# A change to a kernel

A Trainium2 kernel in raw Bass. Each change is traced through the code before it is run; then its result is given, and at the end why.

## The inputs

From the reference program:

~~~python
D_MODEL = 1024
BATCH = 1
SEQ = 128
DEPTH = 2
DEC_BATCH = 1
DEC_SEQ = 256
PAST_LEN = 128
GRID_W = 64
GROUP_W = D_MODEL // 4
HEAD_DIM = 64
MIX_W = 4 * GROUP_W
CONV_W = GROUP_W
MLA_HEADS = GROUP_W // HEAD_DIM
MLA_NOPE = HEAD_DIM
MLA_ROPE = HEAD_DIM // 2
MLA_V = HEAD_DIM
Q_LORA = D_MODEL // 4
KV_LORA = D_MODEL // 8
RET_HEADS = GROUP_W // HEAD_DIM
RET_DK = HEAD_DIM
RET_DV = HEAD_DIM
RET_CHUNK = 64
POOL_WINDOWS = (2, 4, 8, 16)
POOL_GROUPS = 4
POOL_CH = GROUP_W // POOL_GROUPS
PEER_HEADS = 8
PEER_N_KEYS = 128
PEER_EXPERTS = PEER_N_KEYS * PEER_N_KEYS
PEER_TOPK = 16
PEER_QDIM = 128
PEER_HALF = PEER_QDIM // 2
ROPE_BASE = 10000.0
AXIS_PAIRS = MLA_ROPE // 4
Q_BLOCK = 128
TOKEN_BLOCK = 128
EPS = 1e-6
OFF_MLA = 3 * CONV_W
OFF_RET = OFF_MLA + Q_LORA + KV_LORA + MLA_ROPE
OFF_POOL = OFF_RET + 4 * GROUP_W
IN_COLS = OFF_POOL + GROUP_W
kernel_name = 'hybrid_diffusion_prefix_step'
~~~

The reference program's inputs, by name, type and shape:

~~~text
x_prompt: float32 [1, 128, 1024]
x_sample: float32 [1, 256, 1024]
cache_mla_ckv: float32 [1, 2, 128, 128]
cache_mla_krope: float32 [1, 2, 128, 32]
state_ret: float32 [1, 2, 2, 4, 64, 64]
c: float32 [1, 1024]
c_ctx: float32 [1024]
w_mod: float32 [2, 1024, 6144]
b_mod: float32 [2, 6144]
norm1: float32 [2, 1024]
norm2: float32 [2, 1024]
w_in: float32 [2, 1024, 2464]
conv_w: float32 [2, 3, 256]
mla_q_norm: float32 [2, 256]
mla_w_uq: float32 [2, 256, 4, 96]
mla_kv_norm: float32 [2, 128]
mla_w_uk: float32 [2, 128, 4, 64]
mla_w_uv: float32 [2, 128, 4, 64]
ret_decay_logit: float32 [2, 2, 4]
pool_w: float32 [2, 4, 64, 64]
pool_scale: float32 [2, 256]
w_out: float32 [2, 1024, 1024]
peer_w_q: float32 [2, 1024, 1024]
peer_subkeys: float32 [2, 8, 2, 128, 64]
peer_u: float32 [2, 16384, 1024]
peer_v: float32 [2, 16384, 1024]
norm_f: float32 [1024]
~~~

## The kernel

This version passes the check below. Parts that the changes do not touch are left out, as marked.

~~~python
from contextlib import ExitStack
import numpy as np
import concourse.bass as bass
from concourse import mybir
F32 = mybir.dt.float32
U32 = mybir.dt.uint32
ALU = mybir.AluOpType
ACT = mybir.ActivationFunctionType
AX = mybir.AxisListType.X
P = 128
D = 1024
DC = D // P
DEPTH = 2
SEQ = 128
DEC = 256
PAST = 128
GROUP_W = D // 4
HD = 64
HEADS = GROUP_W // HD
ROPE = HD // 2
QK = HD + ROPE
Q_LORA = D // 4
KV_LORA = D // 8
# ... lines 24 to 28 left out
OFF_MLA = 3 * GROUP_W
OFF_RET = OFF_MLA + Q_LORA + KV_LORA + ROPE
OFF_POOL = OFF_RET + 4 * GROUP_W
LAT = Q_LORA + KV_LORA + ROPE
# ... lines 33 to 45 left out
TILES = [[0], [1, 2], [3], [4, 5]]
STREAM = [0, 1, 0, 1]
LAYER = [0, 0, 1, 1]
M_OF = [0, 1, 1, 2, 3, 3]
XBUF = [0, 1, 2, 0, 1, 2]
PROJ = [[0], [1, 2], [4, 3], [5]]
POS = [0, 0, 1, 1, 0, 1]
# ... lines 53 to 58 stand in the diff
        return [(1, [("vec",)])]
    if kind in ("logs", "rms"):
        return [(1, [])]
    if kind == "modrow":
        return [(7, [("modrow", *a)])]
# ... lines 64 to 72 left out
        got = [(4, []), (3, [("xnT", *a, b) for b in range(2)])]
# ... lines 74 to 77 left out
        return [(3.3, [])] * 10 + [(2.9, [])] + [(2.4, [])] * 10 + [(1.9, [])] + [(2.9, [])] * 6 + [(1.6, [])]
    if kind == "gatey":
        return [(2, [("gate", 2, a[0], b) for b in range(2)])]
    if kind == "finish":
        return [(4, [])] + ([(4, [])] if a[0] >= 3 else [])
# ... lines 83 to 94 stand in the diff
        for t in ts:
            got += [(3, [("q", t)]), (2, [("qT", t)])]
        got += [(4, [("kT", m, h) for h in range(HEADS)]), (2, [("v", m, k) for k in range(nk_of(m))])]
        for t in ts:
            got += [(5, [("sc", t, h) for h in range(HEADS)]), (4, [])]
            got += [(2, [("pT", t, 2 * p), ("pT", t, 2 * p + 1), ("o", t, p)]) for p in range(2)]
        return got
    if kind == "conv":
        return [(4, [])]
    if kind == "ret":
        got = [(1, [("inn", m, 0, i) for i in range(nt)])]
        for h in range(HEADS):
            got.append((2, [("inn", m, h + 1, i) for i in range(nt) if h + 1 < HEADS] + [("oh", m, h)]))
        got += [(1, []), (2, [("st", m)])] if STREAM[m] == 0 else []
        for t in ts:
# ... lines 110 to 113 left out
    if kind == "out":
        return [(4, [("gate", 1, m, b) for b in range(2)])] + [(8, [("mix", t, b)]) for b in range(2) for t in ts]
    assert kind == "q"
    return [(1.7 * nt, [("qp", m, h)]) for h in range(PEER_H)]
def loads(stage):
    kind, *a = stage
    got = [(w, 0.0) for w, _ in beats(stage)]
# ... lines 121 to 130 left out
        got[0] = (0.0, 2.4)
    elif kind == "finish":
        got = [(0.0, 4.2)] + [(0.0, 3.5)] * (n - 1)
    elif kind == "out":
        got = [got[0]] + [(w, 1.4) for w, _ in got[1:]]
    elif kind in ("mla", "conv", "ret"):
        ts, nt, s = TILES[a[0]], len(TILES[a[0]]), STREAM[a[0]]
        if kind == "conv":
            return [(0.0, 2.7 if nt == 1 else 4.5)]
        if kind == "mla":
            for i in range(nt):
                got[i] = (0.0, 2.3 if s else 1.5)
                got[2 * nt + 2 * i] = (1.5, 1.8 if s else 0.5)
                got[4 * nt + 2 + 4 * i] = (1.5, 2.0)
                got[4 * nt + 2 + 4 * i + 1] = (0.0, 2.0)
        else:
            inner, outer = 0.45 * nt, 0.85 * nt if s else 0.2
# ... lines 148 to 153 left out
            for i in range(nt):
                got[n - 2 * nt + 2 * i] = (0.0, 3.5)
    if kind in ("ln", "mla", "ret"):
        got = [(p + HANDOVER_US, v + HANDOVER_US) for p, v in got]
# ... lines 158 to 160 left out
def weight_blocks(stage):
    kind, *a = stage
    if kind == "modrow":
        yield ("w_mod", a[0], [(512 * a[1], 512)], ("modrow", *a))
    elif kind == "in":
# ... lines 166 to 174 stand in the diff
            yield ("w_out", LAYER[a[0]], [(512 * b, 512)], ("mix", TILES[a[0]][-1], b))
    elif kind == "q":
        for b in range(2):
            yield ("peer_w_q", LAYER[a[0]], [(512 * b, 512)], ("qp", a[0], 4 * b + 3))
def announced(stage):
# ... lines 180 to 182 left out
    elif kind == "logs":
        yield from [("abs_logit", 0), ("log1p", 0), ("decay_log", 0)]
# ... lines 185 to 190 left out
    elif kind == "decay":
        yield from (("decay_arg", (a[0], h)) for h in range(HEADS))
        yield from (("decay_exp", (a[0], h)) for h in range(HEADS))
        yield from (("decay_col", (a[0], i)) for i in range(2 * HEADS))
# ... lines 195 to 198 left out
    elif kind == "ln":
# ... lines 200 to 203 left out
        yield ("hT", tuple(a))
        if a[0] == 2:
            yield from (("h2", (a[1], b)) for b in range(2))
    elif kind == "in":
        m = a[0]
        yield ("za", m)
        yield ("rqk", m)
        for t in PROJ[m]:
# ... lines 212 to 217 stand in the diff
            yield ("ctxT", m)
        for t in TILES[m]:
            yield ("sumsq", ("mla", t))
            yield ("std", ("mla", t))
# ... lines 222 to 227 left out
            yield from (("pT", (t, h)) for h in range(HEADS))
            yield from (("y_mla", (t, p)) for p in range(2))
        yield from (("kT", (m, h)) for h in range(HEADS))
        yield from (("v", (m, k)) for k in range(nk_of(m)))
    elif kind == "conv":
        yield ("y_conv", a[0])
    elif kind == "ret":
        m = a[0]
        if STREAM[m] == 0:
# ... lines 237 to 247 left out
    elif kind == "out":
        yield from (("gate", (a[0], b)) for b in range(2))
        yield from (("mixed", t) for t in TILES[a[0]])
    elif kind == "q":
        yield from (("qp", (a[0], h)) for h in range(PEER_H))
    elif kind == "score":
        yield from (("scores", (a[0], b)) for b in range(4))
    elif kind == "topk":
        yield from [("gate_arg", a[0]), ("gate_exp", a[0]), ("picked", a[0])]
# ... lines 257 to 265 left out
def mixers(m):
    return [("mla", m), ("conv", m), ("ret", m), ("pool", m)]
# ... lines 268 to 274 left out
        total, n, at, got = sum(w for w, _ in main), len(side), 0, []
# ... lines 276 to 297 left out
        got = []
# ... lines 299 to 336 left out
for _n in range(len(M_OF) * PICKS):
# ... lines 338 to 350 left out
        for key in beats(what)[i][1]:
# ... lines 352 to 358 left out
    blocks.sort(key=lambda b: bank[b[3]][1] * ring + bank[b[3]][0])
    return ring, order, bank, blocks, value
def hybrid_step(nc, a, c, outs):
    y_prompt, y_sample, new_ckv, new_krope, new_state = outs
    RING, ORDER, BANK, BLOCKS, VALUE = plan()
    WSLOTS = 2
    block_at = {}
    for n, (what, layer, cols, last) in enumerate(BLOCKS):
        block_at[what, layer, last] = n
    landed_at, per_slot = [], [0] * WSLOTS
    for n, (_, _, cols, _) in enumerate(BLOCKS):
        per_slot[n % WSLOTS] += 16 * len(cols)
        landed_at.append(per_slot[n % WSLOTS])
    with ExitStack() as ctx:
        def sb(name, shape, dt=F32):
            return ctx.enter_context(nc.sbuf_tensor(name, shape, dt))
        def sem(name):
            return ctx.enter_context(nc.semaphore(name))
        ident = sb("ident", [P, P])
# ... lines 378 to 384 left out
        cond = sb("cond", [P, 2 * DC + 30])
# ... lines 386 to 389 left out
        w_ukv = sb("w_ukv", [P, 2, GROUP_W])
# ... lines 391 to 396 left out
        moda = sb("moda", [P, DEPTH, 2, 2, DC])
# ... lines 398 to 401 left out
        hT = sb("hT", [P, DC, DEC])
        yT = hT
        xn = sb("xn", [P, D])
        wring = sb("wring", [P, WSLOTS, DC, 512])
        mrow = sb("mrow", [P, 2, 512])
        za = sb("za", [P, 6, DEC])
        normf = za[:, 0:4, :].rearrange("p f n -> p (f n)")
        rqk = sb("rqk", [P, 4, DEC])
        zm = sb("zm", [P, 2, LAT])
        zp = sb("zp", [P, 2, GROUP_W])
        rv = sb("rv", [P, 2, 2, GROUP_W])
        scratch = sb("scratch", [P, 6144])
        at = [0]
        def part(n):
            at[0] += n
            return scratch[:, at[0] - n:at[0]]
        lat = part(2 * 384).rearrange("p (i n) -> p i n", i=2)
        q_tok = part(384)
        qlT = part(512).rearrange("p (k n) -> p k n", k=2)
        ckvT = part(384)
        qT = part(1024).rearrange("p (h n) -> p h n", h=4)
        kT = part(4 * 384).rearrange("p (h n) -> p h n", h=4)
        gate_row = scratch[:, at[0] - 4 * 384:at[0] - 4 * 384 + D]
        vtok = part(768).rearrange("p (k n) -> p k n", k=3)
        pooled = part(512).rearrange("p (b n) -> p b n", b=2)
        rk = part(256)
        assert at[0] <= 6144, at[0]
        at[0] = 0
        s_sb = part(2048)
        cand = part(2048)
        tv = part(256).rearrange("p (n k) -> p n k", k=TOPK)
        ti = part(256).bitcast(U32).rearrange("p (n k) -> p n k", k=TOPK)
        tif = part(256).rearrange("p (n k) -> p n k", k=TOPK)
        cv = part(128).rearrange("p (n k) -> p n k", k=TOPK)
        sel = part(128).bitcast(U32).rearrange("p (n k) -> p n k", k=TOPK)
        sel2 = part(256).bitcast(U32).rearrange("p (q n) -> p q n", q=2)
        self_ = part(256).rearrange("p (q n) -> p q n", q=2)
        e12 = part(256).rearrange("p (q n) -> p q n", q=2)
        assert at[0] <= 6144, at[0]
        rel = s_sb[:, 1024:1024 + 6 * P].rearrange("p (r n) -> p r n", r=2)
        vec_rows = scratch[0:96, 0:2 * P].rearrange("p (r n) -> p r n", r=2)
# ... lines 443 to 448 stand in the diff
        inn = sb("inn", [P, 2, 2, DEC])
        o_tok = sb("o_tok", [P, 2, GROUP_W])
        state_out = inn[0:HD, 0, :, :].rearrange("p i n -> p (i n)")
        eidx = sb("eidx", [P, 2, PICKS], U32)
# ... lines 453 to 461 left out
        psum = [ctx.enter_context(nc.psum_tensor(f"bank{i}", [P, 512], F32)) for i in range(RING)]
        ysum = ctx.enter_context(nc.psum_tensor("ysum", [P, 2, 512], F32))
        bank_filled = [sem(f"bank_filled{i}") for i in range(RING)]
        bank_free = [sem(f"bank_free{i}") for i in range(RING)]
# ... lines 466 to 474 left out
        zm_ready = sem("zm_ready")
# ... lines 476 to 479 left out
        sumsq_ready = sem("sumsq_ready")
        std_ready = sem("std_ready")
        xn_ready = sem("xn_ready")
        hT_ready = sem("hT_ready")
# ... lines 484 to 489 stand in the diff
        qtok_ready = sem("qtok_ready")
        qT_ready = sem("qT_ready")
        row_max_ready = sem("row_max_ready")
        probs_ready = sem("probs_ready")
# ... lines 494 to 540 left out
        def slot(*key):
            return BANK[key][0]
        def use(*key):
            return BANK[key][1] + 1
        def nth(name, key):
            return VALUE[name, key]
# ... lines 547 to 557 left out
        def tok(m, t):
            return TILES[m].index(t), slice(P * POS[t], P * POS[t] + P)
        def span(tiles):
            return slice(P * POS[tiles[0]], P * POS[tiles[0]] + P * len(tiles))
# ... lines 562 to 592 left out
        def _(sp):
# ... lines 594 to 596 left out
            def weight(n):
                what, layer, cc, last = BLOCKS[n]
# ... lines 599 to 601 left out
                for c0, w in cc:
                    sp.dma_start(wring[:, n % WSLOTS, :, off:off + w],
                                 a[what][layer].rearrange("(k p) n -> p k n", p=P)[:, :, c0:c0 + w])\
                      .then_inc(w_landed[n % WSLOTS], 16)
                    off += w
            sp.dma_start(ident[:, :], c["ident"]).then_inc(ident_landed, 16)
# ... lines 608 to 612 left out
            for dst, src in SMALL:
                sp.dma_start(dst, src).then_inc(small_landed, 16)
            for i in range(2):
                sp.dma_start(x[:, 1 + i, :], a["x_sample"][0, P * i:P * i + P, :]).then_inc(x_landed[1 + i], 16)
            def layer_constants(l):
                for dst, src in layer_loads(l):
                    sp.dma_start(dst, src).then_inc(layer_landed, 16)
# ... lines 620 to 623 left out
            for stage, i, *_ in ORDER:
                if stage == "groups" or i:
                    continue
                if stage == ("keys", 1):
                    sp.wait_ge(picked_ready, nth("picked", 2))
                    sp.wait_ge(mixed_ready, nth("mixed", TILES[1][-1]))
# ... lines 630 to 633 left out
                for what, layer, _, last in weight_blocks(stage):
                    while n <= block_at[what, layer, last]:
# ... lines 636 to 638 left out
        def _(pe):
            def weights(what, layer, last):
                n = block_at[what, layer, last]
                pe.wait_ge(w_landed[n % WSLOTS], landed_at[n])
                return wring[:, n % WSLOTS, :, :]
            def start(_):
# ... lines 645 to 648 left out
                pe.transpose(ps[:, 0:VC], vec_rows[0:VC, 0, :], ident[0:VC, 0:VC])
                pe.transpose(ps[:, VC:VC + 96], vec_rows[0:96, 1, :], ident[0:96, 0:96]).then_inc(bank_filled[slot("vec")], 1)
                pe.wait_ge(cond_ready, nth("cond", 0))
            def modrow(l, j):
                key = ("modrow", l, j)
                w = weights("w_mod", l, key)
                pe.wait_ge(bank_free[slot(*key)], use(*key))
                ps = psum[slot(*key)]
                for k in range(DC):
# ... lines 658 to 669 left out
            def keys(l):
# ... lines 671 to 673 left out
                for b in range(2):
                    pe.wait_ge(bank_free[slot("sk", l, b)], use("sk", l, b))
                    ps = psum[slot("sk", l, b)]
                    for i in range(4):
                        h = 4 * b + i
                        mm = pe.transpose(ps[:, P * i:P * i + P], cand[:, P * h:P * h + P], ident[:, :])
                    mm.then_inc(bank_filled[slot("sk", l, b)], 1)
            def ln(which, t):
                i, cc = tok(M_OF[t], t)
                yield
                pe.wait_ge(xn_ready, nth("xn", (which, t)))
                for b in range(2):
# ... lines 686 to 688 left out
                    for k in range(4):
                        mm = pe.transpose(ps[:, P * k:P * k + P], xn[:, P * (4 * b + k):P * (4 * b + k) + P], ident[:, :])
                    mm.then_inc(bank_filled[slot(*key)], 1)
                yield
                if which == 2:
                    pe.wait_ge(hT_ready, nth("hT", (which, t)))
                    for b in range(2):
                        key = ("h2tok", t, b)
                        pe.wait_ge(bank_free[slot(*key)], use(*key))
                        ps = psum[slot(*key)]
                        for k in range(4):
                            mm = pe.transpose(ps[:, P * k:P * k + P], hT[:, 4 * b + k, cc], ident[:, :])
# ... lines 701 to 749 stand in the diff
                for t in TILES[m]:
                    yield
                for t in TILES[m]:
                    i, cc = tok(m, t)
                    if s == 1 and i == 0:
                        pe.wait_ge(bank_free[slot("ctxT", m)], use("ctxT", m))
                        ps = psum[slot("ctxT", m)]
                        pe.transpose(ps[:, 0:P], ctx_ckv[:, :], ident[:, :]).then_inc(bank_filled[slot("ctxT", m)], 1)
# ... lines 758 to 760 left out
                    for k in range(3):
                        mm = pe.transpose(ps[:, P * k:P * k + P], lat[:, i, P * k:P * k + P], ident[:, :])
                    mm.then_inc(bank_filled[slot("latT", t)], 1)
                    yield
                for t in TILES[m]:
                    i, cc = tok(m, t)
# ... lines 767 to 769 left out
                    for k in range(2):
                        mm = pe.matmul(ps[:, 0:HEADS * QK], qlT[:, k, cc], w_uq[:, k, :], start=(k == 0), stop=(k == 1))
# ... lines 772 to 776 left out
                    for h in range(HEADS):
                        mm = pe.transpose(ps[0:QK, P * h:P * h + P], q_tok[:, QK * h:QK * h + QK], ident[:, :])
# ... lines 779 to 782 left out
                for h in range(HEADS):
# ... lines 784 to 786 left out
                    for k in range(nk):
                        if s == 0:
                            kr = zm[:, POS[TILES[m][0]], Q_LORA + KV_LORA:LAT]
                        else:
                            kr = ctx_kr[:, :] if k == 0 else krr[:, k - 1, :]
                        mm = pe.matmul(ps[HD:QK, P * k:P * k + P], kr, ident[:, :], start=True, stop=True)
                    mm.then_inc(bank_filled[slot("kT", m, h)], 1)
                yield
                for k in range(nk):
                    pe.wait_ge(bank_free[slot("v", m, k)], use("v", m, k))
                    ps = psum[slot("v", m, k)]
                    pe.matmul(ps[:, 0:GROUP_W], ckvT[:, P * k:P * k + P], w_ukv[:, 1, :],
# ... lines 799 to 801 left out
                for t in TILES[m]:
                    _, cc = tok(m, t)
                    pe.wait_ge(qT_ready, nth("qT", t))
                    for h in range(HEADS):
# ... lines 806 to 808 left out
                        pe.matmul(ps[:, 0:P * nk], qT[0:QK, h, cc], kT[0:QK, h, 0:P * nk],
# ... lines 810 to 813 left out
                    for h in range(HEADS):
                        pe.wait_ge(bank_free[slot("pT", t, h)], use("pT", t, h))
                        ps = psum[slot("pT", t, h)]
                        for k in range(nk):
                            mm = pe.transpose(ps[:, P * k:P * k + P], probs[:, h, P * k:P * k + P], ident[:, :])
# ... lines 819 to 829 left out
            def ret(m):
                l, s, nt = LAYER[m], STREAM[m], len(TILES[m])
                T = P * nt
                pe.wait_ge(rqk_ready, nth("rqk", m))
                def inner(h):
                    q, g = h // 2, HD * (h % 2)
                    for i in range(nt):
                        pe.wait_ge(bank_free[slot("inn", m, h, i)], use("inn", m, h, i))
                        ps = psum[slot("inn", m, h, i)]
                        pe.matmul(ps[:, 0:T], rqk[g:g + HD, 2 + q, span([TILES[m][i]])],
                                                          rqk[g:g + HD, q, span(TILES[m])], start=True, stop=True).then_inc(bank_filled[slot("inn", m, h, i)], 1)
                inner(0)
                yield
                for h in range(HEADS):
# ... lines 844 to 846 left out
                    for i in range(nt):
                        pe.wait_ge(bank_free[slot("inn", m, h, i)], use("inn", m, h, i) + 1)
                        pe.wait_ge(rvg_ready, nth("rvg", TILES[m][i]))
                    pe.wait_ge(bank_free[slot("oh", m, h)], use("oh", m, h))
                    ps = psum[slot("oh", m, h)]
                    for j in range(nt):
                        for i in range(nt):
                            mm = pe.matmul(ps[:, 192 * j:192 * j + HD], inn[:, h % 2, i, P * j:P * j + P],
                                           rv[:, POS[TILES[m][i]], 0, HD * h:HD * h + HD], start=(i == 0), stop=(i == nt - 1))
                        if s == 1:
                            mm = pe.matmul(ps[:, 192 * j + HD:192 * j + 3 * HD], rqk[g:g + HD, q, P * j:P * j + P],
# ... lines 858 to 860 left out
                if s == 0:
# ... lines 862 to 865 left out
                    for r in range(2):
                        for h in range(HEADS):
                            o = HD * (HEADS * r + h)
                            mm = pe.matmul(ps[0:HD, o:o + HD], xn[:, 512 + o:512 + o + HD], rv[:, POS[TILES[m][0]], 0, HD * h:HD * h + HD],
# ... lines 870 to 882 left out
            def pool_(m):
                l, s, nt = LAYER[m], STREAM[m], len(TILES[m])
                T = P * nt
                for t in TILES[m]:
                    pe.wait_ge(zp_ready, nth("zp", t))
                for b in range(2):
                    pe.wait_ge(bank_free[slot("pl", m, b)], use("pl", m, b))
                    ps = psum[slot("pl", m, b)]
                    for g in range(2):
                        n = 2 * b + g
                        half = slice(HD * g, HD * g + HD)
                        for i in range(nt):
                            mm = pe.matmul(ps[half, P * i:P * i + P], zp[:, POS[TILES[m][i]], HD * n:HD * n + HD], band[:, s + i, n, :],
                                           start=True, stop=True)
                            if s == 1:
                                c0 = P - 8 if i == 0 else P
# ... lines 899 to 921 left out
            def out(m):
# ... lines 923 to 926 left out
                for b in range(2):
                    w = weights("w_out", LAYER[m], ("mix", TILES[m][-1], b))
                    for t in TILES[m]:
                        _, cc = tok(m, t)
# ... lines 931 to 938 left out
            def query(m):
                T = P * len(TILES[m])
                for t in TILES[m]:
                    pe.wait_ge(hT_ready, nth("hT", (2, t)))
# ... lines 943 to 952 left out
            def score(t):
                m = M_OF[t]
                _, cc = tok(m, t)
                pe.wait_ge(sk_ready, nth("sk", LAYER[m]))
# ... lines 957 to 1020 left out
        def _(act):
            def std(key, *parts):
                act.wait_ge(sumsq_ready, nth("sumsq", key))
                for dst, src, n in parts:
                    ins = act.activation(dst, src, ACT.Sqrt, scale=1.0 / n, bias=EPS)
                ins.then_inc(std_ready, 1)
            def start(_):
                act.wait_ge(bank_filled[slot("vec")], use("vec"))
                act.activation(cols[:, :], psum[slot("vec")][:, 0:VC + 96], ACT.Copy)\
# ... lines 1030 to 1032 left out
                act.activation(cond[:, 0:2 * DC].rearrange("p (k s) -> p s k", s=2), cols[:, 0:16].rearrange("p (s k) -> p s k", s=2), ACT.Silu)\
# ... lines 1034 to 1040 left out
            def modrow(l, j):
# ... lines 1042 to 1046 left out
                act.activation(mrow[:, j % 2, :], psum[slot("modrow", l, j)][:, :], ACT.Copy)\
                   .then_inc(bank_free[slot("modrow", l, j)], 1)
                act.wait_ge(bank_free[slot("modrow", l, j)], use("modrow", l, j) + 1)
                act.sem_inc(mrow_ready, 1)
            def keys(l):
                for b in range(2):
                    act.wait_ge(bank_filled[slot("sk", l, b)], use("sk", l, b))
                    act.activation(skT[:, 4 * b:4 * b + 4, :].rearrange("p h n -> p (h n)"), psum[slot("sk", l, b)][:, 0:512], ACT.Copy)\
                       .then_inc(bank_free[slot("sk", l, b)], 1)
                    act.wait_ge(bank_free[slot("sk", l, b)], use("sk", l, b) + 1)
                act.sem_inc(sk_ready, 1)
# ... lines 1058 to 1067 left out
            def ln(which, t):
                m = M_OF[t]
                l, s = LAYER[m], STREAM[m]
                _, cc = tok(m, t)
                if early(which, t):
                    act.wait_ge(bank_filled[slot("xnT", 2, 0, 1)], use("xnT", 2, 0, 1))
                    act.wait_ge(rms_ready, nth("rms", t))
                    act.activation(xn[:, :], x[:, XBUF[t], :], ACT.Copy, scale=stat[:, 47 + t:48 + t]).then_inc(xn_ready, 1)
# ... lines 1076 to 1079 left out
                for b in range(2):
# ... lines 1081 to 1083 left out
                    for k in range(4):
                        f = 4 * b + k
                        ins = act.activation(hT[:, f, cc], ps[:, P * k:P * k + P], ACT.Identity,
# ... lines 1087 to 1091 left out
                act.sem_inc(hT_ready, 1)
                yield
                if which == 2:
                    for b in range(2):
                        act.wait_ge(bank_filled[slot("h2tok", t, b)], use("h2tok", t, b))
                        act.activation(h2[:, XBUF[t], 512 * b:512 * b + 512], psum[slot("h2tok", t, b)][:, 0:512], ACT.Copy)\
                           .then_inc(bank_free[slot("h2tok", t, b)], 1)
                        act.wait_ge(bank_free[slot("h2tok", t, b)], use("h2tok", t, b) + 1)
# ... lines 1100 to 1150 stand in the diff
                act.wait_ge(bank_filled[slot("rvg", TILES[m][-1])], use("rvg", TILES[m][-1]))
                for t in TILES[m]:
                    std(("mla", t), (stat[:, 18:19], stat[:, 16:17], Q_LORA), (stat[:, 19:20], stat[:, 17:18], KV_LORA))
                    yield
                if s == 1:
                    act.wait_ge(bank_filled[slot("ctxT", m)], use("ctxT", m))
                    act.activation(ckvT[:, 0:P], psum[slot("ctxT", m)][:, 0:P], ACT.Copy)\
                       .then_inc(bank_free[slot("ctxT", m)], 1)
                    act.wait_ge(bank_free[slot("ctxT", m)], use("ctxT", m) + 1)
                    act.sem_inc(ctxT_ready, 1)
                for t in TILES[m]:
                    i, cc = tok(m, t)
                    if s == 0:
                        act.wait_ge(lat_ready, nth("lat", t))
                        act.dma_start(new_ckv[0, l], lat[:, 0, Q_LORA:Q_LORA + KV_LORA]).then_inc(cache_stored, 16)
                        act.dma_start(new_krope[0, l], zm[:, POS[t], Q_LORA + KV_LORA:LAT]).then_inc(cache_stored, 16)
                    act.wait_ge(bank_filled[slot("latT", t)], use("latT", t))
                    ps = psum[slot("latT", t)]
                    for k in range(2):
                        act.activation(qlT[:, k, cc], ps[:, P * k:P * k + P], ACT.Identity,
                                       scale=cols[:, QNORM + 2 * l + k:QNORM + 2 * l + k + 1])
                    k0 = P * (i + nk - len(TILES[m]))
                    act.activation(ckvT[:, k0:k0 + P], ps[:, 2 * P:3 * P], ACT.Copy).then_inc(bank_free[slot("latT", t)], 1)
                    act.wait_ge(bank_free[slot("latT", t)], use("latT", t) + 1)
                    act.sem_inc(latT_ready, 1)
                    yield
                for t in TILES[m]:
                    _, cc = tok(m, t)
                    yield
                    act.wait_ge(bank_filled[slot("qT", t)], use("qT", t))
                    act.activation(qT[0:QK, :, cc], psum[slot("qT", t)][0:QK, 0:512], ACT.Copy)\
                       .then_inc(bank_free[slot("qT", t)], 1)
                    act.wait_ge(bank_free[slot("qT", t)], use("qT", t) + 1)
                    act.sem_inc(qT_ready, 1)
                    yield
                for h in range(HEADS):
                    act.wait_ge(bank_filled[slot("kT", m, h)], use("kT", m, h))
                    act.activation(kT[0:QK, h, 0:P * nk], psum[slot("kT", m, h)][0:QK, 0:P * nk], ACT.Copy)\
                       .then_inc(bank_free[slot("kT", m, h)], 1)
                    act.wait_ge(bank_free[slot("kT", m, h)], use("kT", m, h) + 1)
                    act.sem_inc(kT_ready, 1)
                yield
                for k in range(nk):
                    act.wait_ge(bank_filled[slot("v", m, k)], use("v", m, k))
                    act.activation(vtok[:, k, :], psum[slot("v", m, k)][:, 0:GROUP_W], ACT.Copy)\
                       .then_inc(bank_free[slot("v", m, k)], 1)
                    act.wait_ge(bank_free[slot("v", m, k)], use("v", m, k) + 1)
                    act.sem_inc(v_ready, 1)
                yield
                for t in TILES[m]:
                    _, cc = tok(m, t)
# ... lines 1202 to 1212 left out
                    for h in range(HEADS):
# ... lines 1214 to 1216 left out
                        act.activation(pT[:, h % 2, 0:P * nk], psum[slot("pT", t, h)][:, 0:P * nk], ACT.Copy)\
                           .then_inc(bank_free[slot("pT", t, h)], 1)
                        act.wait_ge(bank_free[slot("pT", t, h)], use("pT", t, h) + 1)
                        act.sem_inc(pT_ready, 1)
                        if h % 2:
                            act.wait_ge(bank_filled[slot("o", t, h // 2)], use("o", t, h // 2))
                            act.activation(yT[:, 2 + h // 2, cc], psum[slot("o", t, h // 2)][:, 0:P], ACT.Copy)\
                               .then_inc(bank_free[slot("o", t, h // 2)], 1)
                            act.wait_ge(bank_free[slot("o", t, h // 2)], use("o", t, h // 2) + 1)
                            act.sem_inc(y_mla_ready, 1)
                            yield
            def ret(m):
                for h in range(HEADS + 1):
                    yield
                if STREAM[m] == 0:
# ... lines 1232 to 1235 left out
                    act.activation(state_out[:, :], psum[slot("st", m)][0:HD, 0:512], ACT.Copy)\
                       .then_inc(bank_free[slot("st", m)], 1)
                    act.wait_ge(bank_free[slot("st", m)], use("st", m) + 1)
                    act.sem_inc(state_ready, 1)
                    act.dma_start(new_state[0, LAYER[m]].rearrange("r h k v -> k (r h) v"),
                                  state_out[:, :].rearrange("k (n v) -> k n v", v=HD)).then_inc(state_stored, 16)
                    yield
                for t in TILES[m]:
                    _, cc = tok(m, t)
# ... lines 1245 to 1249 left out
                    act.activation(yT[:, 4:6, cc], ps[:, 0:2 * P].rearrange("p (k n) -> p k n", k=2), ACT.Copy)\
                       .then_inc(bank_free[slot(*key)], 1)
                    act.wait_ge(bank_free[slot(*key)], use(*key) + 1)
                    act.sem_inc(y_ret_ready, 1)
                    yield
            def pool_(m):
                T = P * len(TILES[m])
                l = LAYER[m]
                for b in range(2):
                    act.wait_ge(bank_filled[slot("pl", m, b)], use("pl", m, b))
                    act.activation(pooled[:, b, 0:T], psum[slot("pl", m, b)][:, 0:T], ACT.Copy)\
                       .then_inc(bank_free[slot("pl", m, b)], 1)
                    act.wait_ge(bank_free[slot("pl", m, b)], use("pl", m, b) + 1)
                    act.sem_inc(pooled_ready, 1)
                yield
                for b in range(2):
                    act.wait_ge(bank_filled[slot("plo", m, b)], use("plo", m, b))
                    act.activation(yT[:, 6 + b, span(TILES[m])], psum[slot("plo", m, b)][:, 0:T], ACT.Identity, scale=cols[:, POOLS + 2 * l + b:POOLS + 2 * l + b + 1])\
                       .then_inc(bank_free[slot("plo", m, b)], 1)
                    act.wait_ge(bank_free[slot("plo", m, b)], use("plo", m, b) + 1)
                    act.sem_inc(y_pool_ready, 1)
                yield
            def out(m):
                for b in range(2):
# ... lines 1274 to 1277 left out
                    act.sem_inc(gate_ready, 1)
# ... lines 1279 to 1282 left out
            def query(m):
                T = P * len(TILES[m])
                for h in range(PEER_H):
# ... lines 1286 to 1289 left out
                    act.sem_inc(qp_ready, 1)
                    yield
            def score(t):
                if t:
                    act.wait_ge(picked_ready, nth("picked", t - 1))
                if STREAM[M_OF[t]] == 0:
                    act.wait_ge(cache_stored, 32 * (LAYER[M_OF[t]] + 1))
                for b in range(4):
# ... lines 1298 to 1301 left out
                    act.sem_inc(scores_ready, 1)
# ... lines 1303 to 1309 left out
            def finish(t):
                yield
                if t >= 3:
                    std(("final", t), (stat[:, 1:2], stat[:, 0:1], D))
                    act.wait_ge(final_ready, nth("final", t))
                    dst = y_prompt[0] if t == 3 else y_sample[0, P * (t - 4):P * (t - 4) + P, :]
                    act.dma_start(dst, xn[:, :]).then_inc(y_stored, 16)
                    yield
            def groups(t, lo, hi):
                def group(i):
                    act.wait_ge(u_free, PICKS * t + G * i + G)
                    act.activation(act_dot[:, :], dot[:, :], ACT.Gelu_apprx_tanh).then_inc(gelu_done, 1)
                    for r in range(G):
# ... lines 1323 to 1329 left out
                        act.activation(diag[:, (n - 1) % DIAGS, :], ident[:, :], ACT.Copy, scale=coef[:, i % 2, r:r + 1]).then_inc(diag_built, 1)
# ... lines 1331 to 1374 left out
        def _(dve):
# ... lines 1376 to 1379 left out
            def rstd(dst, key):
                dve.sem_inc(sumsq_ready, 1)
                dve.wait_ge(std_ready, nth("std", key))
                dve.reciprocal(dst, dst).then_inc(dve_done, counted())
                dve.wait_ge(dve_done, steps[0])
            def start(_):
                for b in range(RING):
                    dve.sem_inc(bank_free[b], 1)
                dve.memset(cond[:, :], 0.0).then_inc(cond_padded, 1)
                dve.wait_ge(ident_landed, 16)
                dve.tensor_reduce(pair_sum[:, :], ident[:, :].rearrange("p (g r) -> p r g", g=4)[:, 0:2, :], AX, ALU.add).then_inc(pair_sum_ready, 1)
# ... lines 1391 to 1417 left out
            def decay_(l):
# ... lines 1419 to 1426 left out
                for h in range(HEADS):
# ... lines 1428 to 1431 left out
                    dve.scalar_tensor_tensor(out=mid, in0=ident[:, :], scalar=K_SCALE, in1=mid, op0=ALU.mult, op1=ALU.add).then_inc(dve_done, counted())
                    dve.wait_ge(dve_done, steps[0])
                dve.wait_ge(decay_col_ready, nth("decay_col", (l, 7)))
            def rms(t):
# ... lines 1436 to 1440 left out
                dve.sem_inc(rms_ready, 1)
            def ln(which, t):
# ... lines 1443 to 1453 left out
                dve.wait_ge(xn_ready, nth("xn", (which, t)))
                yield
                dve.wait_ge(bank_filled[slot("xnT", which, t, 1)], use("xnT", which, t, 1))
                yield
# ... lines 1458 to 1472 stand in the diff
                    return cs[:, i, k, :].unsqueeze(1).to_broadcast([P, heads, ROPE])
                dve.tensor_tensor(tmp, src, table(0), ALU.mult).then_inc(dve_done, counted())
                dve.wait_ge(dve_done, steps[0])
                hs = tmp2[:, 0:heads * ROPE].rearrange("p (h a o e) -> p h a o e", h=heads, a=2, o=2)
# ... lines 1477 to 1482 left out
                return dve.tensor_tensor(dst, tmp, tmp2[:, 0:heads * ROPE].rearrange("p (h n) -> p h n", h=heads), ALU.add)
            tmp1, tmp2 = xn[:, 0:256], xn[:, 256:512]
            def mla(m):
                l, s, nk = LAYER[m], STREAM[m], nk_of(m)
                for t in TILES[m]:
                    i, _ = tok(m, t)
                    z = zm[:, POS[t], :]
                    if m == 1 and i == 0:
                        dve.wait_ge(bank_filled[slot("xnT", 1, t + 1, 1)], use("xnT", 1, t + 1, 1))
                    dve.wait_ge(zm_ready, nth("zm", t))
# ... lines 1493 to 1500 left out
                    if s == 1:
                        rope(krr[:, i:i + 1, :], z[:, Q_LORA + KV_LORA:LAT].unsqueeze(1), i, 1,
# ... lines 1503 to 1510 left out
                for t in TILES[m]:
# ... lines 1512 to 1522 left out
                    dve.sem_inc(qtok_ready, 1)
# ... lines 1524 to 1545 left out
            def conv(m):
                T = P * len(TILES[m])
                l = LAYER[m]
                dve.wait_ge(za_ready, nth("za", m))
                dve.wait_ge(bank_filled[slot("rvg", TILES[m][-1])], use("rvg", TILES[m][-1]))
                u, acc = xn[:, 0:T], xn[:, 256:256 + T]
                for f in range(2):
# ... lines 1553 to 1555 left out
                    dve.tensor_tensor(u, za[:, 2 + f, span(TILES[m])], za[:, 4 + f, span(TILES[m])], ALU.mult).then_inc(dve_done, counted())
# ... lines 1557 to 1559 left out
                    dve.scalar_tensor_tensor(out=acc[:, 1:T], in0=u[:, 0:T - 1], scalar=w(0), in1=acc[:, 1:T],
                                                  op0=ALU.mult, op1=ALU.add).then_inc(dve_done, counted())
                    dve.wait_ge(dve_done, steps[0])
                    dve.scalar_tensor_tensor(out=acc[:, 0:T - 1], in0=u[:, 1:T], scalar=w(2), in1=acc[:, 0:T - 1],
                                                  op0=ALU.mult, op1=ALU.add).then_inc(dve_done, counted())
                    dve.wait_ge(dve_done, steps[0])
                    ins = dve.tensor_tensor(yT[:, f, span(TILES[m])], acc, za[:, f, span(TILES[m])], ALU.mult)
# ... lines 1567 to 1572 left out
            def ret(m):
                l, s, nt = LAYER[m], STREAM[m], len(TILES[m])
                T = P * nt
                def outer(h):
# ... lines 1577 to 1579 left out
                    for j in range(nt):
# ... lines 1581 to 1592 left out
                        if j == nt - 1:
# ... lines 1594 to 1600 left out
                for h in range(HEADS):
                    for i in range(nt):
# ... lines 1603 to 1605 left out
                        dve.tensor_tensor(inn[:, h % 2, i, 0:T], ps[:, 0:T],
                                                        decay[:, h, P - P * i:P - P * i + T], ALU.mult).then_inc(bank_free[slot(*key)], 1)
# ... lines 1608 to 1625 left out
                for t in TILES[m]:
# ... lines 1627 to 1644 left out
                    dve.tensor_tensor(o_tok[:, i, :], o_tok[:, i, :], rv[:, POS[t], 1, :], ALU.mult).then_inc(ret_out_ready, 1)
# ... lines 1646 to 1648 left out
            def out(m):
                yield
                for b in range(2):
                    dve.wait_ge(gate_ready, nth("gate", (m, b)))
                    hb = slice(512 * b, 512 * b + 512)
                    for t in TILES[m]:
# ... lines 1655 to 1660 left out
                        if b:
                            ins.then_inc(mixed_ready, 1)
                            dve.wait_ge(mixed_ready, nth("mixed", t))
# ... lines 1664 to 1748 left out
            def finish(t):
# ... lines 1750 to 1754 left out
                dve.sem_inc(y_taken, 1)
# ... lines 1756 to 1929 left out
~~~

## The check

Each version is built for the chip and then run in the instruction-level simulator with its race detector on. The run must end, and the outputs must be finite and agree with the reference within bounds. A version can fail by a data race, a semaphore race, a deadlock, NaN or inf, wrong values, a read of memory that it has not written, or a refusal by the build. The simulator fills memory that was never written with NaN and refuses most reads of bytes that still belong to an earlier tile. The race detector takes semaphore waits and drains, with what follows from them, as order. Queue order serves between TensorE's matmuls and transposes, except in the row-tile case below; on another engine it does not order a compute instruction's write after an earlier compute instruction's read, whatever the distance. It also counts as data races, when nothing orders them, two engines on one PSUM bank and 32-partition quadrant, reads included; two matmuls from different row tiles of one tiling mode into one bank and quadrant; and two Pool instructions in which different Q7 cores both read or both write the same 16 partitions, the cores being counted from each operand's start partition. A wait on an engine's compute instruction covers its earlier compute instructions. Most reads of SBUF or PSUM bytes last written under another tensor's name are refused, padding included.

## Change 1, to the kernel above

~~~diff
--- before.py
+++ after.py
@@ -53,6 +53,19 @@
 SH1, SC1, G1, SH2, SC2, G2 = range(6)
 def nk_of(m):
     return 1 if STREAM[m] == 0 else 3
+def projection(m):
+    ts = PROJ[m]
+    got = [("zm", t) for t in ts] + [("wide", m, "conv", t) for t in ts]
+    for old, new in (("conv", "mixed"), ("mixed", "qk")):
+        for t in ts:
+            got += [("turn", m, old, t), ("wide", m, new, t)]
+    for t in ts:
+        got += [("turn", m, "qk", t), ("rvg", t)]
+    return got
+PARTS = ["conv", "mixed", "qk"]
+TURNED = {"conv": 4, "mixed": 2, "qk": 4}
+def staged(m, part, t):
+    return (PARTS.index(part) * len(PROJ[m]) + PROJ[m].index(t)) % 4
 def beats(stage):
     kind, *a = stage
     if kind == "start":
@@ -83,12 +96,7 @@
     m = a[0]
     ts, nt = TILES[m], len(TILES[m])
     if kind == "in":
-        ts = PROJ[m]
-        nt = len(ts)
-        got = [(6, [("zm", t)]) for t in ts] + [(1.7 * nt, [("a", m, f)]) for f in range(6)]
-        got += [(3.4, [("zp", t)]) for t in ts] + [(1.7 * nt, [("rqk", m, f)]) for f in range(4)]
-        got += [(3.4, [("rk", m)])] if STREAM[m] == 0 else []
-        return got + [(7, [("rvg", t)]) for t in ts]
+        return [(1.7 if key[0] == "turn" else 5.2, [key]) for key in projection(m)]
     if kind == "mla":
         got = [(3, [])] * nt
         got += [(2, ([("ctxT", m)] if STREAM[m] and t == ts[0] else []) + [("latT", t)]) for t in ts]
@@ -166,9 +174,9 @@
         m = a[0]
         last = PROJ[m][-1]
         yield ("w_in", LAYER[m], [(OFF_MLA, LAT)], ("zm", last))
-        yield ("w_in", LAYER[m], [(0, 512)], ("a", m, 3))
-        yield ("w_in", LAYER[m], [(512, GROUP_W), (OFF_POOL, GROUP_W)], ("zp", last))
-        yield ("w_in", LAYER[m], [(OFF_RET, 512)], ("rk", m) if STREAM[m] == 0 else ("rqk", m, 3))
+        yield ("w_in", LAYER[m], [(0, 512)], ("wide", m, "conv", last))
+        yield ("w_in", LAYER[m], [(512, GROUP_W), (OFF_POOL, GROUP_W)], ("wide", m, "mixed", last))
+        yield ("w_in", LAYER[m], [(OFF_RET, 512)], ("wide", m, "qk", last))
         yield ("w_in", LAYER[m], [(OFF_RET + 512, 512)], ("rvg", last))
     elif kind == "out":
         for b in range(2):
@@ -212,6 +220,7 @@
             yield ("zm", t)
             yield ("zp", t)
             yield ("rvg", t)
+            yield from (("staged", (m, part, t)) for part in PARTS)
     elif kind == "mla":
         m = a[0]
         if STREAM[m] == 1:
@@ -443,6 +452,7 @@
         qpT = sb("qpT", [P, PEER_H, DEC])
         shared = qpT[:, :, :].rearrange("p h n -> p (h n)")
         probs = shared[:, 0:4 * 384].rearrange("p (h n) -> p h n", h=4)
+        by_token = shared.rearrange("p (n c) -> p n c", n=4)
         pT = sb("pT", [P, 2, 384])
         krr = sb("krr", [P, 2, ROPE])
         stat = sb("stat", [P, 64])
@@ -484,6 +494,7 @@
         za_ready = sem("za_ready")
         rqk_ready = sem("rqk_ready")
         zp_ready = sem("zp_ready")
+        staged_ready = sem("staged_ready")
         rvg_ready = sem("rvg_ready")
         lat_ready = sem("lat_ready")
         latT_ready = sem("latT_ready")
@@ -701,49 +712,32 @@
                         mm.then_inc(bank_filled[slot(*key)], 1)
                     yield
             def project(m):
-                T = P * len(PROJ[m])
                 l = LAYER[m]
                 last = PROJ[m][-1]
-                def by_token(key, t, w, c0, n):
-                    cc = span([t])
+                def tokens(key, t, w, n):
                     pe.wait_ge(bank_free[slot(*key)], use(*key))
                     ps = psum[slot(*key)]
                     for k in range(DC):
-                        mm = pe.matmul(ps[:, 0:n], hT[:, k, cc], w[:, k, c0:c0 + n], start=(k == 0), stop=(k == DC - 1))
-                    mm.then_inc(bank_filled[slot(*key)], 1)
-                def by_feature(key, w, c0):
-                    pe.wait_ge(bank_free[slot(*key)], use(*key))
-                    ps = psum[slot(*key)]
-                    for k in range(DC):
-                        mm = pe.matmul(ps[:, 0:T], w[:, k, c0:c0 + P], hT[:, k, span(PROJ[m])], start=(k == 0), stop=(k == DC - 1))
+                        mm = pe.matmul(ps[:, 0:n], hT[:, k, span([t])], w[:, k, 0:n], start=(k == 0), stop=(k == DC - 1))
                     mm.then_inc(bank_filled[slot(*key)], 1)
                 for t in PROJ[m]:
                     pe.wait_ge(hT_ready, nth("hT", (1, t)))
-                w = weights("w_in", l, ("zm", last))
-                for t in PROJ[m]:
-                    by_token(("zm", t), t, w, 0, LAT)
-                    yield
-                w = weights("w_in", l, ("a", m, 3))
-                for f in range(4):
-                    by_feature(("a", m, f), w, P * f)
-                    yield
-                w = weights("w_in", l, ("zp", last))
-                for f in range(2):
-                    by_feature(("a", m, 4 + f), w, P * f)
-                    yield
-                for t in PROJ[m]:
-                    by_token(("zp", t), t, w, GROUP_W, GROUP_W)
-                    yield
-                w = weights("w_in", l, ("rk", m) if STREAM[m] == 0 else ("rqk", m, 3))
-                for f in range(4):
-                    by_feature(("rqk", m, f), w, P * f)
-                    yield
-                if STREAM[m] == 0:
-                    by_token(("rk", m), TILES[m][0], w, GROUP_W, GROUP_W)
-                    yield
-                w = weights("w_in", l, ("rvg", last))
-                for t in PROJ[m]:
-                    by_token(("rvg", t), t, w, 0, 512)
+                for key in projection(m):
+                    kind, t = key[0], key[-1]
+                    if kind == "zm":
+                        tokens(key, t, weights("w_in", l, ("zm", last)), LAT)
+                    elif kind == "rvg":
+                        tokens(key, t, weights("w_in", l, ("rvg", last)), 512)
+                    elif kind == "wide":
+                        tokens(key, t, weights("w_in", l, ("wide", m, key[2], last)), 512)
+                    else:
+                        part = key[2]
+                        pe.wait_ge(staged_ready, nth("staged", (m, part, t)))
+                        pe.wait_ge(bank_free[slot(*key)], use(*key))
+                        ps = psum[slot(*key)]
+                        for k in range(TURNED[part]):
+                            mm = pe.transpose(ps[:, P * k:P * k + P], by_token[:, staged(m, part, t), P * k:P * k + P], ident[:, :])
+                        mm.then_inc(bank_filled[slot(*key)], 1)
                     yield
             def mla(m):
                 l, s, nk = LAYER[m], STREAM[m], nk_of(m)
@@ -1100,51 +1094,44 @@
                         act.sem_inc(h2_ready, 1)
                     yield
             def project(m):
-                T = P * len(PROJ[m])
                 if m:
                     act.wait_ge(mixed_ready, nth("mixed", TILES[m - 1][-1]))
                     act.wait_ge(cache_stored, 32 * (LAYER[m - 1] + 1))
-                for t in PROJ[m]:
-                    i = POS[t]
-                    act.wait_ge(bank_filled[slot("zm", t)], use("zm", t))
-                    act.activation(zm[:, i, :], psum[slot("zm", t)][:, 0:LAT], ACT.Copy).then_inc(bank_free[slot("zm", t)], 1)
-                    act.wait_ge(bank_free[slot("zm", t)], use("zm", t) + 1)
-                    act.sem_inc(zm_ready, 1)
-                    yield
-                for f in range(6):
-                    act.wait_ge(bank_filled[slot("a", m, f)], use("a", m, f))
-                    act.activation(za[:, f, span(PROJ[m])], psum[slot("a", m, f)][:, 0:T], ACT.Copy)\
-                       .then_inc(bank_free[slot("a", m, f)], 1)
-                    act.wait_ge(bank_free[slot("a", m, f)], use("a", m, f) + 1)
-                    if f == 5:
-                        act.sem_inc(za_ready, 1)
-                    yield
-                for t in PROJ[m]:
-                    i = POS[t]
-                    act.wait_ge(bank_filled[slot("zp", t)], use("zp", t))
-                    act.activation(zp[:, i, :], psum[slot("zp", t)][:, 0:GROUP_W], ACT.Copy)\
-                       .then_inc(bank_free[slot("zp", t)], 1)
-                    act.wait_ge(bank_free[slot("zp", t)], use("zp", t) + 1)
-                    act.sem_inc(zp_ready, 1)
-                    yield
-                for f in range(4):
-                    act.wait_ge(bank_filled[slot("rqk", m, f)], use("rqk", m, f))
-                    act.activation(rqk[:, f, span(PROJ[m])], psum[slot("rqk", m, f)][:, 0:T], ACT.Copy)\
-                       .then_inc(bank_free[slot("rqk", m, f)], 1)
-                    act.wait_ge(bank_free[slot("rqk", m, f)], use("rqk", m, f) + 1)
-                    if f == 3:
-                        act.sem_inc(rqk_ready, 1)
-                    yield
-                if STREAM[m] == 0:
-                    yield
-                for t in PROJ[m]:
-                    i = POS[t]
-                    act.wait_ge(bank_filled[slot("rvg", t)], use("rvg", t))
-                    ps = psum[slot("rvg", t)]
-                    act.activation(rv[:, i, 0, :], ps[:, 0:GROUP_W], ACT.Copy)
-                    act.activation(rv[:, i, 1, :], ps[:, GROUP_W:512], ACT.Silu).then_inc(bank_free[slot("rvg", t)], 1)
-                    act.wait_ge(bank_free[slot("rvg", t)], use("rvg", t) + 1)
-                    act.sem_inc(rvg_ready, 1)
+                for key in projection(m):
+                    kind, t = key[0], key[-1]
+                    i, ps = POS[t], psum[slot(*key)]
+                    act.wait_ge(bank_filled[slot(*key)], use(*key))
+                    if kind == "zm":
+                        act.activation(zm[:, i, :], ps[:, 0:LAT], ACT.Copy).then_inc(bank_free[slot(*key)], 1)
+                        act.wait_ge(bank_free[slot(*key)], use(*key) + 1)
+                        act.sem_inc(zm_ready, 1)
+                    elif kind == "wide":
+                        part = key[2]
+                        n = P * TURNED[part]
+                        if part == "mixed":
+                            act.activation(zp[:, i, :], ps[:, n:512], ACT.Copy)
+                        if part == "qk" and STREAM[M_OF[t]] == 0:
+                            act.activation(rk[:, :], ps[:, GROUP_W:512], ACT.Copy)
+                        act.activation(by_token[:, staged(m, part, t), 0:n], ps[:, 0:n], ACT.Copy).then_inc(bank_free[slot(*key)], 1)
+                        act.wait_ge(bank_free[slot(*key)], use(*key) + 1)
+                        act.sem_inc(staged_ready, 1)
+                        if part == "mixed":
+                            act.sem_inc(zp_ready, 1)
+                    elif kind == "turn":
+                        part = key[2]
+                        dst = {"conv": za[:, 0:4, span([t])], "mixed": za[:, 4:6, span([t])], "qk": rqk[:, :, span([t])]}[part]
+                        n = TURNED[part]
+                        act.activation(dst, ps[:, 0:P * n].rearrange("p (k n) -> p k n", k=n), ACT.Copy).then_inc(bank_free[slot(*key)], 1)
+                        act.wait_ge(bank_free[slot(*key)], use(*key) + 1)
+                        if part == "mixed" and t == PROJ[m][-1]:
+                            act.sem_inc(za_ready, 1)
+                        if part == "qk" and t == PROJ[m][-1]:
+                            act.sem_inc(rqk_ready, 1)
+                    else:
+                        act.activation(rv[:, i, 0, :], ps[:, 0:GROUP_W], ACT.Copy)
+                        act.activation(rv[:, i, 1, :], ps[:, GROUP_W:512], ACT.Silu).then_inc(bank_free[slot(*key)], 1)
+                        act.wait_ge(bank_free[slot(*key)], use(*key) + 1)
+                        act.sem_inc(rvg_ready, 1)
                     yield
             def mla(m):
                 l, s, nk = LAYER[m], STREAM[m], nk_of(m)
@@ -1458,15 +1445,7 @@
                 if which == 2:
                     yield
             def project(m):
-                for _ in range(6 + 2 * len(PROJ[m]) + 4):
-                    yield
-                if STREAM[m] == 0:
-                    dve.wait_ge(bank_filled[slot("rk", m)], use("rk", m))
-                    ps = psum[slot("rk", m)]
-                    dve.tensor_copy(rk[:, :], ps[:, 0:GROUP_W]).then_inc(bank_free[slot("rk", m)], 1)
-                    dve.wait_ge(bank_free[slot("rk", m)], use("rk", m) + 1)
-                    yield
-                for t in PROJ[m]:
+                for _ in projection(m):
                     yield
             def rope(dst, src, i, heads, tmp):
                 def table(k):
~~~

### Trace

1. The diff, in order:
 - `projection(m)`: one key list per projection; `PARTS`, `TURNED` and `staged()` (slot 0 to 3).
 - `beats("in")`: one beat per key, one bank each.
 - `weight_blocks`: the closing keys of the blocks become `("wide", m, part, last)`.
 - `announced("in")`: adds `("staged", (m, part, t))`.
 - `by_token`: a [P, 4, 512] view of `qpT`, which `probs` also shares. New semaphore `staged_ready`.
 - PE `project`: token-major matmuls, then transposes out of `by_token`.
 - ACT `project`: copies to `by_token`, `zp`, `rk`, `za`, `rqk`.
 - DVE `project`: yields only; its copy into `rk` is gone.

2. Key order. With `PROJ[0] = [0]` the list is zm 0, wide conv 0, turn conv 0, wide mixed 0, turn mixed 0, wide qk 0, turn qk 0, rvg 0. With `PROJ[1] = [1, 2]` it is zm 1, zm 2, wide conv 1, wide conv 2, turn conv 1, wide mixed 1, turn conv 2, wide mixed 2, turn mixed 1, wide qk 1, turn mixed 2, wide qk 2, turn qk 1, rvg 1, turn qk 2, rvg 2. PE, ACT and DVE each yield once per key, as many times as there are beats, so the generators stay in step.

3. Shapes. `qpT` holds 8 * 256 = 2048 elements per partition, so four slots of 512 fit exactly. The mixed block is 256 conv columns then 256 pool columns; `n = 256`, so `zp` takes `ps[:, 256:512]`, the pool half. The qk block starts at `OFF_RET`, and `rk` takes columns 256 to 511, the k half. A turn writes at most 4 * 128 = 512 fp32, one bank, and its destination `[P, n, 128]` matches the rearranged source. Transposing [token, feature] slices gives the feature-major layout of the old code. The engines are legal: PE reads SBUF and writes PSUM, ACT reads PSUM and writes SBUF.

4. Weights. Does a ring slot get overwritten while a tile still needs it? Wide conv 2 is the last user of its block, and mixed starts later; qk starts after wide mixed 2; rvg 1 comes after wide qk 2. Each block's uses end before the next block's begin, and the closing key is the true last use. The repeated `pe.wait_ge(w_landed...)` names the same full count. The loader's own wait is in left-out lines. Nothing is wrong in the printed part.

5. Slot reuse in `by_token`. For two tiles: conv 0, 1; mixed 2, 3; qk 4 % 4 = 0 and 1. Wide qk 1 writes slot 0, last read by turn conv 1. ACT has by then waited on `bank_filled` of turn conv 1, which the last transpose increments, so that write is ordered.

6. `rk` moves from DVE to ACT. Does DVE read it in `ret` with an order? The copy precedes the `by_token` copy on ACT; the wait on the latter's `bank_free` covers both. `rqk_ready` follows, PE waits for it before `inn`, and DVE takes `inn` after that matmul. That chain closes it. For m = 2 the test `STREAM[M_OF[t]] == 0` skips tile 4 (M_OF 3) and accepts tile 3, the tile that the old `TILES[m][0]` named. `rk` sits at scratch 5888 to 6143; the topk layout ends at 5888, so they do not overlap.

7. `staged_ready`. ACT increments it once per wide key, in `projection` order. The waits use `nth("staged", (m, part, t))`, whose table comes from `announced`. There the line is `yield from (("staged", (m, part, t)) for part in PARTS)` inside the loop over t: tile-major. Do the two orders agree?
 - m = 0: one tile, conv, mixed, qk give 1, 2, 3 in both orders. No trouble.
 - m = 1, announced: conv 1 = 4, mixed 1 = 5, qk 1 = 6, conv 2 = 7, mixed 2 = 8, qk 2 = 9.
 - m = 1, incremented: conv 1 = 4, conv 2 = 5, mixed 1 = 6, mixed 2 = 7, qk 1 = 8, qk 2 = 9.
 The lines that fill `VALUE` are left out; `nth` is used throughout as a running count per name in yield order, as with `nth("decay_col", (l, 7))` for the last of 8.

8. Running m = 1 with those numbers. PE issues wide conv 1 and wide conv 2; ACT stages both, semaphore 5. PE at turn conv 1 waits for 4 and passes. PE issues wide mixed 1. PE at turn conv 2 waits for 7. ACT copies turn conv 1, stages mixed 1 (semaphore 6), then waits on `bank_filled` of turn conv 2. Only PE's transpose can fill it, and PE is held until 7. The seventh increment is ACT's wide mixed 2, which lies behind that wait. No other engine increments `staged_ready`. The two wait for ever.

9. Could something else fail before that? `by_token` at m = 0 is written before any `probs` of mla(0). At m = 1 ACT first waits for `mixed` of m = 0, which follows the probability transposes. Query and score share `qpT`; their place in `ORDER` is left out, but ACT's own query writes and its copies of the score banks tie those accesses to its queue when they precede it. `yT = hT` stays guarded by the `rvg` fill, still the last key. No earlier fault shows.

10. Forecast: a cyclic wait between PE and ACT in the first two-tile projection, m = 1, at a count of 7 against 6. It does not depend on timing. The only reservation is the unseen filling of `VALUE`; a race over `qpT` is merely possible and ranks below.

Verdict before the run: it deadlocks (chance of passing: 4 in 100).

### Result

The version deadlocked.

~~~text
DeadlockException: Deadlock detected!
simulate(): machine quiescent with 9 timeline(s) still parked — deadlock:
  Core 0: ACT waits for PE, PE waits for ACT.
  Core 0: ACT is stuck at I-5322 (Activation, kernel.py:1124): bank_filled5 (Sem105) is 15 and must be >= 16. PE I-865 (Matmult, kernel.py:739) would add 1, but comes 4 instructions after I-861, where PE is stuck; 49 more instructions would add to it.
  Core 0: PE is stuck at I-861 (EventSemaphore, just before kernel.py:739): staged_ready (Sem133) is 6 and must be >= 7. ACT I-5328 (EventSemaphore, just before kernel.py:1124) would add 1, but comes 4 instructions after I-5322, where ACT is stuck; 11 more instructions would add to it.
  Core 0: PL is stuck at I-13066 (RegisterMove, just before kernel.py:1833): picked_ready (Sem159) is 0 and must be >= 1. DVE I-8455 (TensorTensor, kernel.py:1724) would add 1, but comes 2 instructions after I-8451, where DVE is stuck; 5 more instructions would add to it.
  Core 0: SP is stuck at I-131 (DMACopy, kernel.py:614): bank_filled0 (Sem100) is 16 and must be >= 17. PE I-875 (Matmult, kernel.py:721) would add 1, but comes 13 instructions after I-861, where PE is stuck; 49 more instructions would add to it.
  Core 0: DVE is stuck at I-8451 (TensorReduce, kernel.py:1720): gate_exp_ready (Sem158) is 0 and must be >= 1. ACT I-5346 (
~~~

## Why change 1 failed

Another version passed the same check. Against the failing version:

~~~diff
--- before.py
+++ after.py
@@ -220,7 +220,7 @@
             yield ("zm", t)
             yield ("zp", t)
             yield ("rvg", t)
-            yield from (("staged", (m, part, t)) for part in PARTS)
+        yield from (("staged", key[1:]) for key in projection(m) if key[0] == "wide")
     elif kind == "mla":
         m = a[0]
         if STREAM[m] == 1:
~~~

`announced` fixes the order in which semaphore values are counted. The added line `yield from (("staged", (m, part, t)) for part in PARTS)` stands inside the loop over tiles, so it counts tile-major. For m = 1 that gives conv 1 = 4, mixed 1 = 5, qk 1 = 6, conv 2 = 7. ACT increments in the order of `projection(1)`: conv 1 = 4, conv 2 = 5, mixed 1 = 6, mixed 2 = 7.

Before turn conv 2, PE therefore waits for 7, although conv 2 was staged at 5. ACT has reached 6 and then waits on `bank_filled` for turn conv 2, which only the held transpose completes. The increment to 7, for wide mixed 2, comes later on ACT. This is the message's pair: `staged_ready` is 6 and must be >= 7, `bank_filled5` is 15 and must be >= 16. The other parked engines are likely downstream.

The repair yields the `staged` keys from the `wide` entries of `projection(m)`, so conv 2 counts as 5. That cures the numbering and removes no wait. The rule, that the announcement order must equal the increment order, comes from the code. The wait cycle lies in the instruction streams, so a chip would likely hang too (not run there); the Trainium skill's "Debugging Trainium Hangs" names unsatisfiable semaphore waits as a cause.

The trace in hindsight. The forecast was right. Steps 7 and 8 decided it: the two orders recount to 7 announced against 5 incremented for conv 2, and the stop at 6 against 7 matches the message. The filling of `VALUE` was left out; step 7 inferred a running count from how `nth` is used, and the message's value of 7 confirms it. Step 4 left the loader's wait open, and step 9 left the place of query and score on `qpT` open; the passing version keeps those lines, and its pass in the simulator shows no fault there.

To carry over. When a change adds a counted semaphore whose wait values come from an announcement list, number that list and the actual increments side by side for a case with two tiles. One tile gives the same numbers in both orders and hides the mismatch.
